# A change to a kernel

A Trainium2 kernel in raw Bass. Each change is traced through the code before it is run; then its result is given, and at the end why.

## The inputs

From the reference program:

~~~python
D_MODEL = 2048
BATCH = 1
SEQ = 512
DEPTH = 1
DEC_BATCH = 8
DEC_SEQ = 4
PAST_LEN = 2048
PAGE_SIZE = 128
N_HEADS = 8
HEAD_DIM = 128
ATTN_WIDTH = N_HEADS * HEAD_DIM
N_KV_HEADS = 2
GROUP = N_HEADS // N_KV_HEADS
KV_WIDTH = N_KV_HEADS * HEAD_DIM
IDX_HEADS = 16
IDX_DIM = 64
TOPK_MAX = 256
QBLOCK = 128
ROPE_THETA = 10000.0
CONV_WIDTH = D_MODEL - ATTN_WIDTH
CONV_KERNEL = 31
D_FF = -(-8 * D_MODEL // (3 * 256)) * 256
EPS = 1e-6
SPLIT_SIZES = (ATTN_WIDTH, KV_WIDTH, KV_WIDTH, IDX_HEADS * IDX_DIM, IDX_DIM, IDX_HEADS, 2 * CONV_WIDTH)
IN_WIDTH = sum(SPLIT_SIZES)
kernel_name = 'dsa_conformer_hybrid_step'
_gather_rows = jax.vmap(lambda rows, idx: rows[idx])
_drawn_inputs = setup_inputs
def setup_inputs(seed: int = 0) -> dict:
    key = jax.random.key(seed)
    ks = jax.random.split(key, 20)
    f32 = jnp.float32
    n_pages = PAST_LEN // PAGE_SIZE
    n_pool = (DEC_BATCH * n_pages * 5) // 4
    def nrm(k, shape, s):
        return jax.random.normal(k, shape, f32) * s
    page_table = jax.random.permutation(ks[6], n_pool)[:DEC_BATCH * n_pages].reshape(DEC_BATCH, n_pages).astype(jnp.int32)
    return {
        'x_prompt': nrm(ks[0], (BATCH, SEQ, D_MODEL), 1.0),
        'x_sample': nrm(ks[1], (DEC_BATCH, DEC_SEQ, D_MODEL), 1.0),
        'cache_k': nrm(ks[2], (DEPTH, n_pool, PAGE_SIZE, N_KV_HEADS, HEAD_DIM), 1.0),
        'cache_v': nrm(ks[3], (DEPTH, n_pool, PAGE_SIZE, N_KV_HEADS, HEAD_DIM), 1.0),
        'cache_idx_k': nrm(ks[4], (DEPTH, n_pool, PAGE_SIZE, IDX_DIM), 1.0),
        'state_conv': nrm(ks[5], (DEPTH, DEC_BATCH, CONV_KERNEL - 1, CONV_WIDTH), 0.5),
        'page_table': page_table,
        'norm_attn': 1.0 + nrm(ks[7], (DEPTH, D_MODEL), 0.05),
        'w_in': nrm(ks[8], (DEPTH, D_MODEL, IN_WIDTH), D_MODEL ** -0.5),
        'conv_dw': nrm(ks[9], (DEPTH, CONV_KERNEL, CONV_WIDTH), CONV_KERNEL ** -0.5),
        'conv_dw_bias': nrm(ks[10], (DEPTH, CONV_WIDTH), 0.02),
        'conv_ln_g': 1.0 + nrm(ks[11], (DEPTH, CONV_WIDTH), 0.05),
        'conv_ln_b': nrm(ks[12], (DEPTH, CONV_WIDTH), 0.02),
        'w_out': nrm(ks[13], (DEPTH, D_MODEL, D_MODEL), D_MODEL ** -0.5),
        'norm_ffn': 1.0 + nrm(ks[14], (DEPTH, D_MODEL), 0.05),
        'w_gate': nrm(ks[15], (DEPTH, D_MODEL, D_FF), D_MODEL ** -0.5),
        'w_up': nrm(ks[16], (DEPTH, D_MODEL, D_FF), D_MODEL ** -0.5),
        'w_down': nrm(ks[17], (DEPTH, D_FF, D_MODEL), D_FF ** -0.5),
        'norm_final': 1.0 + nrm(ks[18], (D_MODEL,), 0.05),
    }
def setup_inputs(seed=0):
    import zlib
    import numpy as np
    out = dict(_drawn_inputs(seed))
    spreads = {}
    factors = {'conv_dw_bias': 3.185, 'conv_ln_b': 6.484}
    for name, (base, spread) in spreads.items():
        noise = np.random.default_rng([zlib.crc32(name.encode()), seed]).standard_normal(out[name].shape)
        drawn = base * np.exp(spread * noise) if base else spread * noise
        out[name] = __import__('jax').numpy.asarray(drawn.astype(out[name].dtype))
    for name, factor in factors.items():
        out[name] = (out[name] * factor).astype(out[name].dtype)
    return out
~~~

## The kernel

This version passes the check below. Parts that the changes do not touch are left out, as marked.

~~~python
from contextlib import ExitStack, contextmanager
import numpy as np
import concourse.bass as bass
from concourse import mybir
F32 = mybir.dt.float32
F32R = mybir.dt.float32r
BF16 = mybir.dt.bfloat16
I32 = mybir.dt.int32
ALU = mybir.AluOpType
ACT = mybir.ActivationFunctionType
AX = mybir.AxisListType
P = 128
D = 2048
SEQ = 512
B, T = 8, 4
NS = B * T
NT = SEQ + NS
HALF = NT // 2
KT = D // P
NH, NKV, HD = 8, 2, 128
GRP = NH // NKV
IH, ID = 16, 64
PAST, PAGE = 2048, 128
NPG = PAST // PAGE
CW_, CK = 1024, 31
CT = CW_ // P
DFF = 5632
EPS = 1e-6
KP_, KS_ = min(256, SEQ // 4), min(256, (PAST + T) // 4)
INVALID, TAKEN, MASKED = -3.0e38, -3.3e38, -1.0e30
ISCALE = float(ID) ** -0.5 * float(IH) ** -0.5
ASCALE = float(HD) ** -0.5
COL_Q, COL_K, COL_V, COL_QI, COL_KI = 0, 1024, 1280, 1536, 2560
COL_U = COL_KI + ID + IH
KIW = ID + IH
EARLY = 3
LATE = 8
NA = 10
ND = CK - NA
CN = ND + 1
RING = 4
IB = 4
SLOTS = 4
SPP = 2
UK = 8
CH, CJ = 4, 11
DK = (6, 5)
P_QI = 0
P_U = P_QI + 4
P_Q = P_U + 8
P_K = P_Q + 4
P_V = P_K + 1
P_OUT = P_V + 1
P_FFN = P_OUT + KT // 2
P_CH = CJ + KT // 2
P_ALL = P_FFN + CH * P_CH
M_U, M_OUT, M_ALL = 2 * P_U + 1, 2 * P_OUT + 1, 2 * P_ALL + 1
NCONST = 13
NSK = PAST + NS
SW = [P * (i + 1) for i in range(4)]
SO = [0, 0, 256, 640]
BO = [0, 128, 384, 768]
class Unit:
    def __init__(self, p, q):
        self.n = 4 * p + 2 + q
        self.slot = (2 + q) % RING
        self.fill = p + (2 + q) // RING + 1
        self.first = isinstance(p, int) and self.n < RING
class Chain:
    def __init__(self, eng, sem):
        self.eng, self.sem, self.n, self.reg = eng, sem, 0, 0
    def link(self, ins):
        ins.then_inc(self.sem, 1)
        self.n += 1
        self.eng.wait_ge(self.sem, self.n + self.reg)
    @contextmanager
    def loop(self, start, end, per):
        n0 = self.n
        with self.eng.Fori(start, end) as i:
            self.reg = per * (i - start)
            yield i
        assert self.n == n0 + per
        self.n, self.reg = n0 + per * (end - start), 0
def build(nc, a, o):
    with ExitStack() as ctx:
        def sem(name):
            return ctx.enter_context(nc.semaphore(name))
        base = -(-nc.sbuf_base // 32) * 32
        ctx.enter_context(nc.sbuf_tensor("fence", [P, 53194], F32))
        def at(name, shape, dt, offset):
            return nc.alloc_sbuf_tensor_at(name, shape, dt, offset=base + offset)
# ... lines 92 to 97 left out
        ident = at("ident", [P, P], F32, C0)
# ... lines 99 to 103 left out
        S0 = C0 + 2816
        qT = at("qT", [P, 8, NT], F32, S0)
        kT = at("kT", [P, NKV, NT], F32, S0 + 17408)
        vN = at("vN", [P, 5, 256], F32, S0 + 21760)
# ... lines 108 to 117 left out
        R0 = S0 + 62656
# ... lines 119 to 138 left out
        gbuf = at("gbuf", [P, SEQ + CK - 1 + B * (CK - 1 + T)], F32, R0)
# ... lines 140 to 145 left out
        cout = at("cout", [CK - 1 + NS, CW_], F32, S0 + 26880)
        tapS = at("tapS", [P, B, T, CK], F32, S0 + 17408)
        y2 = at("y2", [P, SEQ], F32, S0 + 21760)
        tap = at("tap", [P, 2, SEQ], F32, S0 + 49728)
        vT = at("vT", [P, NKV, NT], F32, S0 + 49728)
        kN = at("kN", [P, 5, 256], F32, S0 + 38848)
        mu = at("mu", [P, NT], F32, S0 + 21760)
        rl = at("rl", [P, NT], F32, S0 + 23936)
        sq = at("sq", [P, 2, NT], F32, S0 + 49728)
        pP = at("pP", [P, 3, SEQ], F32, S0 + 36672)
        pPT = at("pPT", [P, 2, 4, P], F32, S0 + 42816)
        pages = at("pages", [P, SLOTS, 4, 256], F32, R0)
        kpT = at("kpT", [P, 2, NKV, 512], F32, R0 + 16384)
        pS = at("pS", [P, NSK], F32, S0 + 36672)
        pST = at("pST", [P, 17, P], F32, S0 + 44992)
        h = at("h", [P, KT, NT], F32, S0)
        hidh = at("hidh", [P, CJ, NT], F32R, S0 + 34816)
        hidl = at("hidl", [P, CJ, NT], F32R, S0 + 58752)
        gt = at("gt", [P, NT], F32, S0 + 82688)
# ... lines 165 to 173 left out
        page = at("page", [P, B * NPG], I32, S0 + 35904)[64:65, :]
        m8 = at("m8", [P, 4, 8], F32, S0 + 36416)
        ps = ctx.enter_context(nc.psum_tensor("ps", [P, 8, 512], F32))
        s_raw = [sem(f"s_raw{i}") for i in range(RING)]
        s_hi, s_lo = sem("s_hi"), sem("s_lo")
        s_mm = sem("s_mm")
        s_ev = sem("s_ev")
        s_proj = sem("s_proj")
        s_const, s_cst = sem("s_const"), sem("s_cst")
        s_ct, s_cc = sem("s_ct"), sem("s_cc")
        s_xn = [sem("s_xn0"), sem("s_xn1")]
        s_xt, s_xe, s_xg, s_xh, s_xl = sem("s_xt"), sem("s_xe"), sem("s_xg"), sem("s_xh"), sem("s_xl")
        s_ssq = sem("s_ssq")
        s_sp = [sem("s_sp0"), sem("s_sp1")]
        s_rs, s_rd, s_rb, s_tab = sem("s_rs"), sem("s_rd"), sem("s_rb"), sem("s_tab")
        s_dve, s_pool = sem("s_dve"), sem("s_pool")
        s_wt, s_wtc = sem("s_wt"), sem("s_wtc")
        s_is, s_ir, s_ia = sem("s_is"), sem("s_ir"), sem("s_ia")
# ... lines 192 to 198 left out
        s_sg, s_conv, s_tg, s_tt, s_co = sem("s_sg"), sem("s_conv"), sem("s_tg"), sem("s_tt"), sem("s_co")
# ... lines 200 to 205 left out
                                                           ("l1", "yc", "sqd", "sqm", "l2", "sd", "yn", "yh"))
        s_mu, s_rl, s_ysl = sem("s_mu"), sem("s_rl"), sem("s_ysl")
        s_mix = sem("s_mix")
        s_qp = sem("s_qp")
        s_s, s_nm, s_p, s_pn, s_pt, s_pc, s_o, s_oh, s_ol = (sem("s_" + x) for x in
                                                             ("s", "nm", "p", "pn", "pt", "pc", "o", "oh", "ol"))
        s_pg = [sem(f"s_pg{i}") for i in range(SLOTS)]
        s_pgp = [sem(f"s_pgp{i}") for i in range(SLOTS)]
        s_chunk = sem("s_chunk")
        s_kca, s_kcd, s_ks = sem("s_kca"), sem("s_kcd"), sem("s_ks")
        s_gb, s_gm, s_gp, s_gn, s_gt, s_gc, s_gh, s_gl = (sem("s_g" + x) for x in "bmpntchl")
        s_xr = [sem("s_xr0"), sem("s_xr1")]
        s_h, s_sqh, s_sqs = sem("s_h"), sem("s_sqh"), sem("s_sqs")
        s_r2, s_r2s, s_r2d = sem("s_r2"), sem("s_r2s"), sem("s_r2d")
        s_n2h, s_n2 = sem("s_n2h"), sem("s_n2")
        s_silu, s_hm, s_hh, s_hid = sem("s_silu"), sem("s_hm"), sem("s_hh"), sem("s_hid")
        s_gf, s_yt, s_ys, s_yd = (sem("s_" + x) for x in ("gf", "yt", "ys", "yd"))
# ... lines 223 to 234 left out
        kc = a["cache_k"][0].rearrange("n s k d -> n s (k d)")
        vc = a["cache_v"][0].rearrange("n s k d -> n s (k d)")
        ic = a["cache_idx_k"][0]
        NPOOL = ic.shape[0]
        block = ctx.enter_context(nc.Block())
        def halves(ap):
            return ap.rearrange("p (h n) -> p h n", h=2)
        def tile_of(buf, j):
            return buf[:, bass.ds(j, 1), :].rearrange("p a (h n) -> p (a h) n", h=2)
        def acc(slot, p0=0, p1=P):
            return ps[p0:p1, 2 * slot:2 * slot + 2, 0:HALF]
        flat = ps[:, :, :].rearrange("p b n -> p (b n)")
        score_row = flat[:, 0:NSK]
        gs = gbuf[:, SEQ + CK - 1:].rearrange("p (b s) -> p b s", b=B)
        def row_banks(i):
            return flat[0:tok[i], D * (i % 2):D * (i % 2) + D]
        def pv_bank(kv):
            return ps[:, (7, 4)[kv], 0:4 * GRP * T].rearrange("p (b g t) -> p g b t", b=4, g=GRP)
        def mixed(x, kv, g):
            c0 = SEQ + 4 * T * g
            return x[:, GRP * kv:GRP * kv + GRP, c0:c0 + 4 * T].rearrange("p g (b t) -> p g b t", b=4)
        def rows_out(eng, dst, src, last, width, sem_done):
            eng.copy(dst[:, 0:4, :], src.rearrange("p (i d) -> p i d", i=4))
            eng.copy(dst[0:NS, 4, :], last).then_inc(sem_done, 1)
        def store_rows(eng, prompt, sample, src, sem_done):
            eng.dma_start(prompt.rearrange("(i p) d -> p i d", p=P), src[:, 0:4, :]).then_inc(sem_done, 16)
            eng.dma_start(sample, src[0:NS, 4, :]).then_inc(sem_done, 16)
        def index_pages(eng, b, g0, g1, landed):
            if b >= IB:
                eng.wait_ge(s_it, 2 * (b - IB + 1))
            with eng.Fori(g0, g1) as g:
                pg = eng.value_load(page[0:1, bass.ds(b * NPG + g, 1)], min_val=0, max_val=NPOOL - 1)
                eng.dma_start(idxN[:, b % IB, bass.ds(g, 1), :].rearrange("p a d -> p (a d)"),
                              ic[bass.ds(pg, 1), :, :].rearrange("a s d -> (a s) d")).then_inc(landed[b % IB], 16)
        def page_chunks(eng, k0, k1, landed):
            def chunks(src, n, p0, first):
                for s in range(SLOTS):
                    if not first:
                        eng.wait_ge(s_chunk, n + s - SLOTS + 1)
                    for k in range(k0, k1):
                        pg = eng.value_load(page[0:1, bass.ds(p0 + 4 * s + k, 1)], min_val=0, max_val=NPOOL - 1)
                        eng.dma_start(pages[:, s, k, :], src[bass.ds(pg, 1), :, :].rearrange("a s d -> (a s) d")
                                      ).then_inc(landed[s], 16)
            eng.wait_ge(s_page, 16)
            eng.wait_ge(s_mix, CT)
            for g in range(2):
                for v, src in enumerate((kc, vc)):
                    first = g == 0 and v == 0
                    if first:
                        chunks(src, 0, 0, True)
                    with eng.Fori(1 if first else 0, 16 // SLOTS) as r:
                        chunks(src, 32 * g + 16 * v + SLOTS * r, 64 * g + 4 * SLOTS * r, False)
        @block.sync
        def _(sp):
            def load(u, src, k=UK, cols=P):
                if not u.first:
                    sp.wait_ge(s_lo, u.n - RING + 1)
                sp.dma_start(raw[:, u.slot, 0:k, 0:cols], src).then_inc(s_raw[u.slot], 16)
            def col(w, c, hf):
                return w[:, UK * hf:UK * hf + UK, bass.ds(c, P)]
# ... lines 295 to 309 left out
            def conv_input(i):
                for q in range(4):
                    load(Unit(P_U + i, q), col(w_in, COL_U + P * i + CW_ * (q // 2), q % 2))
# ... lines 313 to 320 left out
                    load(Unit(P_Q + i, q), col(w_in, COL_Q + 256 * i + P * (q // 2), q % 2))
            for q in range(8):
                load(Unit(P_K, q), col(w_in, COL_K + P * (q // 2), q % 2))
            def residual(i, s):
                sp.dma_start(xTr[:, s, :], xT_dram[:, bass.ds(2 * i + s, 1), :].rearrange("p a n -> p (a n)")
                             ).then_inc(s_xr[s], 16)
            for q in range(4):
                load(Unit(P_OUT, q), col(w_out, P * (q // 2), q % 2))
            page_chunks(sp, 0, SPP, s_pg)
            sp.wait_ge(s_sp[0], 48)
            sp.wait_ge(s_sp[1], 32)
            sp.wait_ge(s_gl, 4)
            for s in range(2):
                residual(0, s)
            with sp.Fori(1, 8) as i:
                for q in range(4):
                    load(Unit(P_OUT + i, q), col(w_out, 256 * i + P * (q // 2), q % 2))
                    if q % 2:
                        sp.wait_ge(s_ev, M_OUT + 2 * i + q // 2 - 1)
                        residual(i, q // 2)
            with sp.Fori(0, CH) as c:
# ... lines 342 to 345 left out
                with sp.Fori(0, 8) as i:
                    for q in range(4):
                        hf = q % 2
                        load(Unit(p0 + CJ + i, q),
                             w_down[:, bass.ds(CJ * c + DK[0] * hf, DK[hf]), bass.ds(256 * i + P * (q // 2), P)],
                             k=DK[hf])
            sp.wait_ge(s_mm, 2 * M_ALL)
            sp.dma_start(gfb[:, :], a["norm_final"].partition_broadcast(P)).then_inc(s_gf, 16)
            for i in range(5):
# ... lines 355 to 364 left out
        def _(pool):
# ... lines 366 to 404 left out
            def low(u):
                pool.wait_ge(s_hi, u.n + 1)
                nc.gpsimd.tensor_tensor(wlo[:, u.slot, :, :], raw[:, u.slot, :, :], whi[:, u.slot, :, :].bitcast(F32),
                                        ALU.subtract).then_inc(s_lo, 1)
            def tap_sums(c, a0, a1):
                for k in range(max(a0, 1), a1):
                    n = (NA - 1) * c + k
                    pool.wait_ge(s_tap, NA * c + k + 1)
                    if k >= 2:
                        pool.wait_ge(s_add, n - 1)
                    nc.gpsimd.tensor_tensor(y2[:, :], y2[:, :], tap[:, (k - 1) % 2, :], ALU.add).then_inc(s_add, 1)
            def sampled_products(c):
                pool.wait_ge(s_tg, c + 1)
                if not (isinstance(c, int) and c == 0):
                    pool.wait_ge(s_ssum, 2 * c)
                for t in range(T):
                    nc.gpsimd.tensor_tensor(tapS[:, :, t, :], gs[:, :, t:t + CK], cw[:, bass.ds(c, 1), :].to_broadcast(
                        [P, B, CK]), ALU.mult).then_inc(s_smul, 1)
# ... lines 423 to 425 left out
            def conv_step(i):
                for q in range(4):
                    if q == 0:
                        sampled_products(i - 1)
                    tap_sums(i - 1, NA * q // 4, NA * (q + 1) // 4)
                    low(Unit(P_U + i, 4 + q))
# ... lines 432 to 438 left out
            def lows(p):
                for q in range(4):
                    low(Unit(p, 4 + q))
# ... lines 442 to 446 left out
            pool.wait_ge(s_rl, 1)
            for c in range(CT):
                nc.gpsimd.tensor_tensor(y[:, c, :], y[:, c, :], rl[:, :], ALU.mult).then_inc(s_yn, 1)
            with pool.Fori(P_Q + 3, P_OUT) as p:
                lows(p)
            pool.wait_ge(s_nc, 2)
            store_rows(pool, o["k_prompt"][0, 0].rearrange("s k d -> s (k d)"),
# ... lines 454 to 459 left out
        def _(act):
            def hi(u, cols=P):
                act.wait_ge(s_raw[u.slot], 16 * u.fill)
                if not u.first:
                    act.wait_ge(s_mm, u.n - RING + 1)
                nc.scalar.copy(whi[:, u.slot, :, 0:cols], raw[:, u.slot, :, 0:cols]).then_inc(s_hi, 1)
            def x_high(n):
                i, kb = divmod(n, 4)
                act.wait_ge(s_xg, n + 1)
                nc.scalar.copy(xhi[:, 4 * kb:4 * kb + 4, P * i:P * i + tok[i]], xg[:, n % 2, :, 0:tok[i]]
                               ).then_inc(s_xh, 1)
            act.wait_ge(s_ct, 1)
            nc.scalar.copy(vec[:, :], ps[:, 0, 0:56]).then_inc(s_cc, 1)
            nc.scalar.copy(cw[:, :, :], ps[:, 1, 0:CT * CK].rearrange("p (c k) -> p c k", c=CT)).then_inc(s_cc, 1)
            for i in range(5):
# ... lines 475 to 497 left out
            def hi4(p):
                for q in range(4):
                    hi(Unit(p, 4 + q))
# ... lines 501 to 532 left out
            def sigmoid_gate(m):
                act.wait_ge(s_ev, m + 1)
                nc.scalar.activation(sg[:, :], sg[:, :], ACT.Sigmoid).then_inc(s_sg, 1)
            def state_rows(c):
                act.wait_ge(s_tt, c + 1)
                nc.scalar.copy(cout[:, bass.ds(c * P, P)], ps[0:CK - 1 + NS, 6, 0:P]).then_inc(s_co, 1)
            def tap_products(c, a0, a1):
                for k in range(a0, a1):
                    if k >= 3:
                        act.wait_ge(s_add, (NA - 1) * c + k - 2)
                    if k == 0:
                        dst = y2[:, :]
                    else:
                        dst = tap[:, (k - 1) % 2, :]
                    nc.scalar.activation(dst, gbuf[:, ND + k:ND + k + SEQ], ACT.Copy,
                                         scale=cw[:, bass.ds(c, 1), ND + k]).then_inc(s_tap, 1)
            def conv_highs(i):
                act.wait_ge(s_tg, i)
                if not (isinstance(i, int) and i == 1):
                    act.wait_ge(s_conv, CN * (i - 1))
                for q in range(4):
                    tap_products(i - 1, NA * q // 4, NA * (q + 1) // 4)
                    hi(Unit(P_U + i, 4 + q))
            def conv_step(i):
                conv_highs(i)
                sigmoid_gate(M_U + 2 * i + 1)
                state_rows(i - 1)
# ... lines 560 to 579 left out
                nc.scalar.activation(y[:, c, :], y[:, c, :], ACT.Silu, bias=vec[:, 48 + c:49 + c],
                                     scale=vec[:, 40 + c:41 + c]).then_inc(s_ysl, 1)
            hi4(P_K)
            hi(Unit(P_V, 4))
            hi(Unit(P_V, 5))
            act.wait_ge(s_nt, 2)
            rows_out(nc.scalar, kN, flat[:, 2048:3072], ps[0:NS, 6, 0:256], 256, s_nc)
            hi(Unit(P_V, 6))
            hi(Unit(P_V, 7))
            act.wait_ge(s_ysl, CT)
            act.wait_ge(s_mm, 2 * M_OUT)
            for c in range(CT):
                nc.scalar.copy(xhi[:, 8 + c, :], y[:, c, :]).then_inc(s_yh, 1)
                if c == 1:
                    act.wait_ge(s_nt, 3)
# ... lines 595 to 619 left out
            for g in range(2):
                for q in range(16 * g, 16 * g + 16):
                    act.wait_ge(s_chunk, 16 * g + q + 1)
                    if q >= 2:
                        act.wait_ge(s_ks, q - 1)
                    nc.scalar.copy(kpT[:, q % 2, 0, :], ps[:, 5, :]).then_inc(s_kca, 1)
                act.wait_ge(s_gm, g + 1)
                if g == 0:
# ... lines 628 to 632 left out
                for c in range(5):
# ... lines 634 to 638 left out
                            "p (k n) -> p k n", k=4)).then_inc(s_gc, 1)
                    else:
                        nc.scalar.copy(pST[0:NS, 16, :], ps[0:NS, 5, 0:P]).then_inc(s_gc, 1)
                act.wait_ge(s_chunk, 32 * g + 32)
                for kv in range(NKV):
                    nc.scalar.copy(mixed(xhi, kv, g), pv_bank(kv)).then_inc(s_gh, 1)
            def square(j):
                act.wait_ge(s_h, j + 1)
                act.wait_ge(s_sqs, j + 1)
                nc.scalar.activation(halves(sq2[:, :]), tile_of(h, j), ACT.Square).then_inc(s_sqh, 1)
            with act.Fori(0, 8) as i:
                for s in range(2):
                    hi(Unit(P_OUT + i, 4 + 2 * s))
                    hi(Unit(P_OUT + i, 5 + 2 * s))
                    square(2 * i + s)
            act.wait_ge(s_r2, 1)
            nc.scalar.activation(halves(rstd2[:, :]), ps[:, 4:6, 0:HALF], ACT.Sqrt, bias=stat[:, 0:1], scale=1.0 / D
                                 ).then_inc(s_r2s, 1)
            for k in range(KT):
                nc.scalar.copy(xhi[:, k, :], hg[:, k, :]).then_inc(s_n2h, 1)
            def ffn_act(c, last):
                p0 = P_FFN + P_CH * c
                with act.Fori(0, CJ) as j:
                    hi(Unit(p0 + j, 4))
                    hi(Unit(p0 + j, 5))
                    act.wait_ge(s_ev, 2 * p0 + 2 * j + 2)
                    nc.scalar.activation(gt[:, :], gt[:, :], ACT.Silu).then_inc(s_silu, 1)
                    hi(Unit(p0 + j, 6))
# ... lines 667 to 684 left out
        def _(dve):
            ve = nc.vector
            ch = Chain(dve, s_dve)
            def lo(u, cols=P):
                dve.wait_ge(s_hi, u.n + 1)
                ve.tensor_tensor(wlo[:, u.slot, :, 0:cols], raw[:, u.slot, :, 0:cols],
                                 whi[:, u.slot, :, 0:cols].bitcast(F32), ALU.subtract).then_inc(s_lo, 1)
            def x_low(n):
                i, kb = divmod(n, 4)
                dve.wait_ge(s_xh, n + 1)
                dst = (slice(None), slice(4 * kb, 4 * kb + 4), slice(P * i, P * i + tok[i]))
                ve.tensor_tensor(xlo[dst], xg[:, n % 2, :, 0:tok[i]], xhi[dst].bitcast(F32), ALU.subtract
                                 ).then_inc(s_xl, 1)
# ... lines 698 to 739 left out
            def rope(dst, slot, m, before, cos, sin, width):
                dve.wait_ge(s_proj, before)
                ve.tensor_tensor(dst, acc(slot), cos, ALU.mult)
                r = width // 2
                for p0 in range(0, P, r):
                    q0 = p0 + r if p0 // r % 2 == 0 else p0 - r
                    ins = ve.tensor_tensor(rt2[p0:p0 + r], acc(slot, q0, q0 + r), sin[p0:p0 + r], ALU.mult)
                ins.then_inc(s_ev, 1)
                dve.wait_ge(s_ev, m + 1)
                ve.tensor_tensor(dst, dst, rt2, ALU.add).then_inc(s_proj, 1)
            def pair(p, first, second, mid=None, lows=True):
                if lows:
                    lo(Unit(p, 4))
                    lo(Unit(p, 5))
                dve.wait_ge(s_mm, 4 * p + 4)
                first()
                if mid:
                    mid()
                if lows:
                    lo(Unit(p, 6))
                    lo(Unit(p, 7))
                dve.wait_ge(s_mm, 4 * p + 6)
                second()
            def rope_pair(p, dst, j, before, cos, sin, width, **more):
                pair(p, lambda: rope(tile_of(dst, j), 0, 2 * p + 1, before, cos, sin, width),
                     lambda: rope(tile_of(dst, j + 1), 1, 2 * p + 2, before + 1, cos, sin, width), **more)
# ... lines 766 to 800 left out
            def topk_waits(count):
                dve.wait_ge(s_topk, count)
                ve.tensor_copy(stat[:, 61:62], stat[:, 60:61])
# ... lines 804 to 821 left out
            ch.link(ve.tensor_tensor(scS[:, PAST:NSK], ps[0:NS, 4, 0:NS], tailm[:, :], ALU.add))
            ve.memset(gbuf[:, 0:CK - 1], 0.0).then_inc(s_xs, 1)
            def taps(c, k0, k1):
                yp = y[:, bass.ds(c, 1), 0:SEQ].rearrange("p a n -> p (a n)")
                for k in range(k0, k1):
                    wk = cw[:, bass.ds(c, 1), k]
                    if k == 0:
                        ve.tensor_scalar(yp, gbuf[:, 0:SEQ], wk, vec[:, bass.ds(32 + c, 1)], ALU.mult, ALU.add
                                         ).then_inc(s_conv, 1)
                    else:
                        dve.wait_ge(s_conv, CN * c + k)
                        ve.scalar_tensor_tensor(yp, gbuf[:, k:k + SEQ], wk, yp, ALU.mult, ALU.add).then_inc(s_conv, 1)
            def convolved(c):
                taps(c, ND // 2, ND)
                ys = y[:, bass.ds(c, 1), SEQ:NT].rearrange("p a n -> p (a n)")
                dve.wait_ge(s_smul, T * c + T)
                ve.reduce_sum(ys, tapS[:, :, :, :].rearrange("p b t k -> p (b t) k"), AX.X).then_inc(s_ssum, 1)
                dve.wait_ge(s_ssum, 2 * c + 1)
                ve.tensor_scalar(ys, ys, vec[:, bass.ds(32 + c, 1)], None, ALU.add).then_inc(s_ssum, 1)
                yp = y[:, bass.ds(c, 1), 0:SEQ].rearrange("p a n -> p (a n)")
                dve.wait_ge(s_conv, CN * c + ND)
                dve.wait_ge(s_add, (NA - 1) * c + NA - 1)
                ve.tensor_tensor(yp, yp, y2[:, :], ALU.add).then_inc(s_conv, 1)
            def gated(c):
                if not (isinstance(c, int) and c == 0):
                    dve.wait_ge(s_conv, CN * c)
                ve.tensor_copy(gs[:, :, 0:CK - 1], stT[:, bass.ds(c, 1), :].rearrange("p a (b s) -> p (a b) s", b=B))
                dve.wait_ge(s_sg, c + 1)
                ve.tensor_tensor(gbuf[:, CK - 1:CK - 1 + SEQ], ga[:, 0:SEQ], sg[:, 0:SEQ], ALU.mult)
                ch.link(ve.tensor_tensor(gs[:, :, CK - 1:], ga[:, SEQ:].rearrange("p (b t) -> p b t", b=B),
                                         sg[:, SEQ:].rearrange("p (b t) -> p b t", b=B), ALU.mult))
                if not (isinstance(c, int) and c == 0):
                    dve.wait_ge(s_tt, c)
                ve.tensor_copy(tg[:, 0:CK - 1], gbuf[:, SEQ:SEQ + CK - 1])
                ve.tensor_copy(tg[:, CK - 1:CK - 1 + NS].rearrange("p (b t) -> p b t", b=B), gs[:, :, CK - 1:]).then_inc(s_tg, 1)
            def plain(dst, slot):
                ve.tensor_tensor(dst, acc(slot), rs2, ALU.mult).then_inc(s_ev, 1)
            def topk_sample(rounds, base):
                with dve.Fori(0, rounds) as r:
                    topk_round(base + 2 * r)
            def topk_round(base):
                half_round(base, 0)
                half_round(base, 1)
            def half_round(base, n):
                if n % 2 == 0:
                    ve.max(m8[0:NS, 0, :], scS[:, :]).then_inc(s_topk, 1)
                else:
                    ve.match_replace(scS[:, :], m8[0:NS, 0, :], scS[:, :], TAKEN).then_inc(s_topk, 1)
                topk_waits(base + n + 1)
            def u_step(c, conv):
                pair(P_U + c, lambda: plain(halves(ga[:, :]), 0), lambda: plain(halves(sg[:, :]), 1),
                     mid=(lambda: taps(c - 1, 0, ND // 2)) if conv else None, lows=False)
                if conv:
                    convolved(c - 1)
                gated(c)
                topk_round(T0 + 2 * c)
# ... lines 878 to 950 left out
            for g in range(2):
                for q in range(16 * g, 16 * g + 16):
                    dve.wait_ge(s_chunk, 16 * g + q + 1)
                    if q >= 2:
                        dve.wait_ge(s_ks, q - 1)
                    ve.tensor_copy(kpT[:, q % 2, 1, :], ps[:, 6, :]).then_inc(s_kcd, 1)
                dve.wait_ge(s_gb, g + 1)
                ch.link(ve.reduce_max(stat[:, 34:35], score_row, AX.X))
                ve.tensor_scalar(stat[:, 32:33], stat[:, 34:35], -ASCALE, None, ALU.mult).then_inc(s_gm, 1)
                dve.wait_ge(s_gp, g + 1)
                ch.link(ve.reciprocal(stat[:, 33:34], stat[:, 33:34]))
                ve.tensor_scalar(pS[:, :], pS[:, :], stat[:, 33:34], None, ALU.mult).then_inc(s_gn, 1)
                for kv in range(NKV):
                    dve.wait_ge(s_gh, 2 * g + kv + 1)
                    ve.tensor_tensor(mixed(xlo, kv, g), pv_bank(kv), mixed(xhi, kv, g).bitcast(F32),
                                     ALU.subtract).then_inc(s_gl, 1)
            ve.memset(sqa[:, :], 0.0).then_inc(s_sqs, 1)
            dve.wait_ge(s_sqs, 1)
            def residual(j, s, count):
                dve.wait_ge(s_xr[s], count)
                ve.tensor_tensor(tile_of(h, j), acc(s), halves(xTr[:, s, :]), ALU.add).then_inc(s_ev, 1)
                dve.wait_ge(s_ev, M_OUT + j + 1)
                ve.tensor_scalar(tile_of(hg, j), tile_of(h, j), vec[:, bass.ds(16 + j, 1)], None, ALU.mult
                                 ).then_inc(s_h, 1)
                dve.wait_ge(s_sqh, j + 1)
                ve.tensor_tensor(sqa[:, :], sqa[:, :], sq2[:, :], ALU.add).then_inc(s_sqs, 1)
                dve.wait_ge(s_sqs, j + 2)
            dve.wait_ge(s_lo, 4 * P_OUT + 6)
            with dve.Fori(0, 8) as i:
                pair(P_OUT + i, lambda: residual(2 * i, 0, 16 * i + 16), lambda: residual(2 * i + 1, 1, 16 * i + 16))
            for k in range(KT):
                dve.wait_ge(s_n2h, k + 1)
                ve.tensor_tensor(xlo[:, k, :], hg[:, k, :], xhi[:, k, :].bitcast(F32), ALU.subtract).then_inc(s_n2, 1)
            dve.wait_ge(s_r2s, 1)
            ch.link(ve.reciprocal(rstd2[:, :], rstd2[:, :]))
            r22 = halves(rstd2[:, :])
            def ffn_dve(c, last):
                p0 = P_FFN + P_CH * c
                def up(j):
                    ve.tensor_tensor(halves(ut[:, :]), acc(1), r22, ALU.mult).then_inc(s_ev, 1)
                    dve.wait_ge(s_ev, 2 * (p0 + j) + 3)
                    dve.wait_ge(s_silu, CJ * c + j + 1)
                    ve.tensor_tensor(ut[:, :], ut[:, :], gt[:, :], ALU.mult).then_inc(s_hm, 1)
                    dve.wait_ge(s_hh, CJ * c + j + 1)
                    ve.tensor_tensor(tile_of(hidl, j), halves(ut[:, :]), tile_of(hidh, j).bitcast(F32), ALU.subtract
                                     ).then_inc(s_hid, 1)
                    dve.wait_ge(s_hid, CJ * c + j + 1)
# ... lines 998 to 1001 left out
                def add(j, s):
                    ve.tensor_tensor(tile_of(h, j), acc(s), tile_of(h, j), ALU.add).then_inc(s_ev, 1)
# ... lines 1004 to 1021 left out
        def _(pe):
            te = nc.tensor
            def unit(u, slot, hf, k=UK, k0=0, cols=P, xh=xhi, xl=xlo):
                pe.wait_ge(s_lo, u.n + 1)
                for t in range(k):
                    for w, x in ((whi, xh), (whi, xl), (wlo, xh)):
                        for half in range(2):
                            ins = te.matmul(ps[0:cols, 2 * slot + half, 0:HALF], w[:, u.slot, t, 0:cols],
                                            x[:, k0 + t, HALF * half:HALF * half + HALF],
                                            start=(hf == 0 and t == 0 and w is whi and x is xh),
                                            stop=(hf == 1 and t == k - 1 and w is wlo))
                ins.then_inc(s_mm, 1)
            def tile(p, s):
                if not (isinstance(p, int) and p == 0 and s == 0):
                    pe.wait_ge(s_ev, 2 * p + s)
                for hf in range(2):
                    unit(Unit(p, 2 * s + hf), s, hf, k0=UK * hf)
            def pair(p):
                tile(p, 0)
                tile(p, 1)
# ... lines 1042 to 1092 left out
            def head_sum(n):
                b, c = divmod(n, 3)
                pe.wait_ge(s_dr, n + 1)
                if c < 2:
                    te.matmul(ps[0:2 * NS, c, :], wsel[:, b, :, :].rearrange("p r n -> p (r n)"), rel[:, n % 2, :],
                              start=(b == 0), stop=(b == B - 1)).then_inc(s_hs, 1)
                else:
                    te.matmul(ps[0:NS, 4, 0:NS], wsel[0:64, b, 0, :], rel[0:64, n % 2, 0:NS],
                              start=(b == 0), stop=(b == B - 1)).then_inc(s_hs, 1)
# ... lines 1102 to 1138 left out
            def new_state(c):
                pe.wait_ge(s_tg, c + 1)
                if not (isinstance(c, int) and c == 0):
                    pe.wait_ge(s_co, c)
                te.transpose(ps[:, 6, 0:P], tg[:, :], ident[:, :]).then_inc(s_tt, 1)
# ... lines 1144 to 1169 left out
            def in_rows(src):
                for i in range(5):
                    for kv in range(NKV):
                        r = tok[i]
                        ins = te.transpose(ps[0:r, 4 + i // 2, 256 * (i % 2) + P * kv:256 * (i % 2) + P * kv + P],
                                           src[:, kv, P * i:P * i + r], ident[:, :])
                ins.then_inc(s_nt, 1)
# ... lines 1177 to 1219 left out
            def keys(q):
                n = 32 * (q // 16) + q % 16
                pe.wait_ge(s_pg[n % SLOTS], 16 * SPP * (n // SLOTS + 1))
                pe.wait_ge(s_pgp[n % SLOTS], 16 * (4 - SPP) * (n // SLOTS + 1))
                if q >= 1:
                    pe.wait_ge(s_kca, q)
                    pe.wait_ge(s_kcd, q)
                for kv in range(NKV):
                    for k in range(4):
                        ins = te.transpose(ps[:, 5 + kv, P * k:P * k + P], pages[:, n % SLOTS, k, P * kv:P * kv + P],
                                           ident[:, :])
                ins.then_inc(s_chunk, 1)
            for g in range(2):
                if g == 1:
# ... lines 1234 to 1270 left out
                for j in range(16):
                    n = 32 * g + 16 + j
                    r0 = 32 * (j // 4)
                    pe.wait_ge(s_pg[n % SLOTS], 16 * SPP * (n // SLOTS + 1))
                    pe.wait_ge(s_pgp[n % SLOTS], 16 * (4 - SPP) * (n // SLOTS + 1))
                    for k in range(4):
                        for kv in range(NKV):
                            ins = te.matmul(ps[:, (7, 4)[kv], 16 * (j // 4):16 * (j // 4) + 16],
                                            pages[:, n % SLOTS, k, P * kv:P * kv + P],
                                            pST[:, 4 * (j % 4) + k, r0 + 16 * kv:r0 + 16 * kv + 16],
                                            start=(j % 4 == 0 and k == 0), stop=False, skip_group_check=True)
                    if j % 4 == 3:
                        for kv in range(NKV):
                            ins = te.matmul(ps[:, (7, 4)[kv], 16 * (j // 4):16 * (j // 4) + 16],
                                            vN[0:NS, 4, P * kv:P * kv + P],
                                            pST[0:NS, 16, r0 + 16 * kv:r0 + 16 * kv + 16],
                                            start=False, stop=True, skip_group_check=True)
                    ins.then_inc(s_chunk, 1)
            pe.wait_ge(s_gl, 4)
            pe.wait_ge(s_mix, CT)
            with pe.Fori(0, 8) as i:
                pair(P_OUT + i)
            pe.wait_ge(s_sqs, KT + 1)
            for half in range(2):
                ins = te.matmul(ps[:, 4 + half, 0:HALF], ones[:, :], sqa[:, HALF * half:HALF * half + HALF],
                                start=True, stop=True)
            ins.then_inc(s_r2, 1)
            pe.wait_ge(s_n2, KT)
            def ffn_pe(c):
                p0 = P_FFN + P_CH * c
                with pe.Fori(0, CJ) as j:
                    pair(p0 + j)
                with pe.Fori(0, 8) as i:
                    for s in range(2):
                        pe.wait_ge(s_ev, 2 * (p0 + CJ + i) + s)
                        for hf in range(2):
                            pe.wait_ge(s_hid, CJ * c + (DK[0] if hf == 0 else CJ))
                            unit(Unit(p0 + CJ + i, 2 * s + hf), s, hf, k=DK[hf], k0=DK[0] * hf, xh=hidh, xl=hidl)
            with pe.Fori(0, CH) as c:
# ... lines 1310 to 1319 left out
_INS = ['x_prompt', 'x_sample', 'cache_k', 'cache_v', 'cache_idx_k', 'state_conv', 'page_table', 'norm_attn', 'w_in',
        'conv_dw', 'conv_dw_bias', 'conv_ln_g', 'conv_ln_b', 'w_out', 'norm_ffn', 'w_gate', 'w_up', 'w_down',
        'norm_final']
_OUTS = [('y_prompt', (1, SEQ, D)), ('y_sample', (B, T, D)), ('k_prompt', (1, 1, SEQ, NKV, HD)),
# ... lines 1324 to 1326 left out
def constants():
    f32 = np.float32
    pos = np.concatenate([np.arange(SEQ), np.tile(PAST + np.arange(T), B)]).astype(f32)
# ... lines 1330 to 1350 left out
def kernel(**inputs):
# ... lines 1352 to 1355 left out
    for name, v in [(n, np.ascontiguousarray(inputs[n])) for n in _INS] + list(constants().items()):
        arrays[f"in_{name}"] = v
        a[name] = nc.dram_tensor(f"in_{name}", v.shape, mybir.dt.from_np(v.dtype), kind="ExternalInput").ap()
    for name, shape in _OUTS:
        o[name] = nc.dram_tensor(f"out_{name}", shape, F32, kind="ExternalOutput").ap()
    a['xT_dram'] = nc.dram_tensor("xT_dram", (D, NT), F32, kind="Internal").ap()
# ... lines 1362 to 1365 left out
~~~

## The check

Each version is built for the chip and then run in the instruction-level simulator with its race detector on. The run must end, and the outputs must be finite and agree with the reference within bounds. A version can fail by a data race, a semaphore race, a deadlock, NaN or inf, wrong values, a read of memory that it has not written, or a refusal by the build. The simulator fills memory that was never written with NaN and refuses most reads of bytes that still belong to an earlier tile.

## Change 1, to the kernel above

~~~diff
--- before.py
+++ after.py
@@ -37,10 +37,10 @@
 LATE = 8
 NA = 10
 ND = CK - NA
-CN = ND + 1
+CN = ND + 2
 RING = 4
 IB = 4
-SLOTS = 4
+SLOTS, RSLOTS = 16, 12
 SPP = 2
 UK = 8
 CH, CJ = 4, 11
@@ -146,6 +146,7 @@
         cout = at("cout", [CK - 1 + NS, CW_], F32, S0 + 26880)
         tapS = at("tapS", [P, B, T, CK], F32, S0 + 17408)
         y2 = at("y2", [P, SEQ], F32, S0 + 21760)
+        y3 = at("y3", [P, SEQ], F32, S0 + 23936)
         tap = at("tap", [P, 2, SEQ], F32, S0 + 49728)
         vT = at("vT", [P, NKV, NT], F32, S0 + 49728)
         kN = at("kN", [P, 5, 256], F32, S0 + 38848)
@@ -154,10 +155,12 @@
         sq = at("sq", [P, 2, NT], F32, S0 + 49728)
         pP = at("pP", [P, 3, SEQ], F32, S0 + 36672)
         pPT = at("pPT", [P, 2, 4, P], F32, S0 + 42816)
-        pages = at("pages", [P, SLOTS, 4, 256], F32, R0)
+        ring_pages = at("ring_pages", [P, RSLOTS, 4, 256], F32, 0)
+        own_pages = at("own_pages", [P, SLOTS - RSLOTS, 4, 256], F32, R0)
         kpT = at("kpT", [P, 2, NKV, 512], F32, R0 + 16384)
         pS = at("pS", [P, NSK], F32, S0 + 36672)
         pST = at("pST", [P, 17, P], F32, S0 + 44992)
+        oS = at("oS", [P, 256], F32, S0 + 36672)
         h = at("h", [P, KT, NT], F32, S0)
         hidh = at("hidh", [P, CJ, NT], F32R, S0 + 34816)
         hidl = at("hidl", [P, CJ, NT], F32R, S0 + 58752)
@@ -179,13 +182,13 @@
         s_mm = sem("s_mm")
         s_ev = sem("s_ev")
         s_proj = sem("s_proj")
-        s_const, s_cst = sem("s_const"), sem("s_cst")
+        s_const = sem("s_const")
         s_ct, s_cc = sem("s_ct"), sem("s_cc")
         s_xn = [sem("s_xn0"), sem("s_xn1")]
         s_xt, s_xe, s_xg, s_xh, s_xl = sem("s_xt"), sem("s_xe"), sem("s_xg"), sem("s_xh"), sem("s_xl")
         s_ssq = sem("s_ssq")
         s_sp = [sem("s_sp0"), sem("s_sp1")]
-        s_rs, s_rd, s_rb, s_tab = sem("s_rs"), sem("s_rd"), sem("s_rb"), sem("s_tab")
+        s_rs, s_rd, s_rb = sem("s_rs"), sem("s_rd"), sem("s_rb")
         s_dve, s_pool = sem("s_dve"), sem("s_pool")
         s_wt, s_wtc = sem("s_wt"), sem("s_wtc")
         s_is, s_ir, s_ia = sem("s_is"), sem("s_ir"), sem("s_ia")
@@ -206,6 +209,7 @@
                                                            ("l1", "yc", "sqd", "sqm", "l2", "sd", "yn", "yh"))
         s_mu, s_rl, s_ysl = sem("s_mu"), sem("s_rl"), sem("s_ysl")
         s_mix = sem("s_mix")
+        s_os, s_ot = sem("s_os"), sem("s_ot")
         s_qp = sem("s_qp")
         s_s, s_nm, s_p, s_pn, s_pt, s_pc, s_o, s_oh, s_ol = (sem("s_" + x) for x in
                                                              ("s", "nm", "p", "pn", "pt", "pc", "o", "oh", "ol"))
@@ -216,7 +220,7 @@
         s_gb, s_gm, s_gp, s_gn, s_gt, s_gc, s_gh, s_gl = (sem("s_g" + x) for x in "bmpntchl")
         s_xr = [sem("s_xr0"), sem("s_xr1")]
         s_h, s_sqh, s_sqs = sem("s_h"), sem("s_sqh"), sem("s_sqs")
-        s_r2, s_r2s, s_r2d = sem("s_r2"), sem("s_r2s"), sem("s_r2d")
+        s_r2, s_r2s = sem("s_r2"), sem("s_r2s")
         s_n2h, s_n2 = sem("s_n2h"), sem("s_n2")
         s_silu, s_hm, s_hh, s_hid = sem("s_silu"), sem("s_hm"), sem("s_hh"), sem("s_hid")
         s_gf, s_yt, s_ys, s_yd = (sem("s_" + x) for x in ("gf", "yt", "ys", "yd"))
@@ -249,7 +253,8 @@
         def row_banks(i):
             return flat[0:tok[i], D * (i % 2):D * (i % 2) + D]
         def pv_bank(kv):
-            return ps[:, (7, 4)[kv], 0:4 * GRP * T].rearrange("p (b g t) -> p g b t", b=4, g=GRP)
+            rows = ps[:, 4, P * kv:P * kv + P].rearrange("p (b v g t) -> p b v g t", b=4, v=NKV, g=GRP)
+            return rows[:, :, kv, :, :].rearrange("p b g t -> p g b t")
         def mixed(x, kv, g):
             c0 = SEQ + 4 * T * g
             return x[:, GRP * kv:GRP * kv + GRP, c0:c0 + 4 * T].rearrange("p g (b t) -> p g b t", b=4)
@@ -266,24 +271,24 @@
                 pg = eng.value_load(page[0:1, bass.ds(b * NPG + g, 1)], min_val=0, max_val=NPOOL - 1)
                 eng.dma_start(idxN[:, b % IB, bass.ds(g, 1), :].rearrange("p a d -> p (a d)"),
                               ic[bass.ds(pg, 1), :, :].rearrange("a s d -> (a s) d")).then_inc(landed[b % IB], 16)
+        def page_slot(n):
+            s = n % SLOTS
+            return ring_pages[:, s, :, :] if s < RSLOTS else own_pages[:, s - RSLOTS, :, :]
         def page_chunks(eng, k0, k1, landed):
-            def chunks(src, n, p0, first):
-                for s in range(SLOTS):
-                    if not first:
-                        eng.wait_ge(s_chunk, n + s - SLOTS + 1)
-                    for k in range(k0, k1):
-                        pg = eng.value_load(page[0:1, bass.ds(p0 + 4 * s + k, 1)], min_val=0, max_val=NPOOL - 1)
-                        eng.dma_start(pages[:, s, k, :], src[bass.ds(pg, 1), :, :].rearrange("a s d -> (a s) d")
-                                      ).then_inc(landed[s], 16)
             eng.wait_ge(s_page, 16)
-            eng.wait_ge(s_mix, CT)
-            for g in range(2):
-                for v, src in enumerate((kc, vc)):
-                    first = g == 0 and v == 0
-                    if first:
-                        chunks(src, 0, 0, True)
-                    with eng.Fori(1 if first else 0, 16 // SLOTS) as r:
-                        chunks(src, 32 * g + 16 * v + SLOTS * r, 64 * g + 4 * SLOTS * r, False)
+            eng.wait_ge(s_mm, 2 * M_OUT)
+            for n in range(64):
+                g, v, s = n // 32, n // 16 % 2, n % SLOTS
+                if n == RSLOTS:
+                    eng.wait_ge(s_mix, CT)
+                if n >= SLOTS:
+                    eng.wait_ge(s_chunk, n - SLOTS + 1)
+                for k in range(k0, k1):
+                    at0 = 64 * g + 4 * (n % 16) + k
+                    pg = eng.value_load(page[0:1, at0:at0 + 1], min_val=0, max_val=NPOOL - 1)
+                    eng.dma_start(page_slot(n)[:, k, :],
+                                  (kc, vc)[v][bass.ds(pg, 1), :, :].rearrange("a s d -> (a s) d")
+                                  ).then_inc(landed[s], 16)
         @block.sync
         def _(sp):
             def load(u, src, k=UK, cols=P):
@@ -321,12 +326,13 @@
                     load(Unit(P_Q + i, q), col(w_in, COL_Q + 256 * i + P * (q // 2), q % 2))
             for q in range(8):
                 load(Unit(P_K, q), col(w_in, COL_K + P * (q // 2), q % 2))
+            page_chunks(sp, 0, SPP, s_pg)
             def residual(i, s):
                 sp.dma_start(xTr[:, s, :], xT_dram[:, bass.ds(2 * i + s, 1), :].rearrange("p a n -> p (a n)")
                              ).then_inc(s_xr[s], 16)
+            sp.wait_ge(s_chunk, 64 - SLOTS + RSLOTS)
             for q in range(4):
                 load(Unit(P_OUT, q), col(w_out, P * (q // 2), q % 2))
-            page_chunks(sp, 0, SPP, s_pg)
             sp.wait_ge(s_sp[0], 48)
             sp.wait_ge(s_sp[1], 32)
             sp.wait_ge(s_gl, 4)
@@ -447,7 +453,7 @@
             pool.wait_ge(s_rl, 1)
             for c in range(CT):
                 nc.gpsimd.tensor_tensor(y[:, c, :], y[:, c, :], rl[:, :], ALU.mult).then_inc(s_yn, 1)
-            with pool.Fori(P_Q + 3, P_OUT) as p:
+            with pool.Fori(P_Q + 3, P_V) as p:
                 lows(p)
             pool.wait_ge(s_nc, 2)
             store_rows(pool, o["k_prompt"][0, 0].rearrange("s k d -> s (k d)"),
@@ -580,12 +586,8 @@
                 nc.scalar.activation(y[:, c, :], y[:, c, :], ACT.Silu, bias=vec[:, 48 + c:49 + c],
                                      scale=vec[:, 40 + c:41 + c]).then_inc(s_ysl, 1)
             hi4(P_K)
-            hi(Unit(P_V, 4))
-            hi(Unit(P_V, 5))
             act.wait_ge(s_nt, 2)
             rows_out(nc.scalar, kN, flat[:, 2048:3072], ps[0:NS, 6, 0:256], 256, s_nc)
-            hi(Unit(P_V, 6))
-            hi(Unit(P_V, 7))
             act.wait_ge(s_ysl, CT)
             act.wait_ge(s_mm, 2 * M_OUT)
             for c in range(CT):
@@ -639,7 +641,11 @@
                             "p (k n) -> p k n", k=4)).then_inc(s_gc, 1)
                     else:
                         nc.scalar.copy(pST[0:NS, 16, :], ps[0:NS, 5, 0:P]).then_inc(s_gc, 1)
+                if g == 1:
+                    hi4(P_V)
                 act.wait_ge(s_chunk, 32 * g + 32)
+                nc.scalar.copy(oS[:, :], ps[:, 7, 0:256]).then_inc(s_os, 1)
+                act.wait_ge(s_ot, g + 1)
                 for kv in range(NKV):
                     nc.scalar.copy(mixed(xhi, kv, g), pv_bank(kv)).then_inc(s_gh, 1)
             def square(j):
@@ -828,9 +834,13 @@
                     if k == 0:
                         ve.tensor_scalar(yp, gbuf[:, 0:SEQ], wk, vec[:, bass.ds(32 + c, 1)], ALU.mult, ALU.add
                                          ).then_inc(s_conv, 1)
+                    elif k == 1:
+                        ve.tensor_scalar(y3[:, :], gbuf[:, 1:1 + SEQ], wk, None, ALU.mult).then_inc(s_conv, 1)
                     else:
-                        dve.wait_ge(s_conv, CN * c + k)
-                        ve.scalar_tensor_tensor(yp, gbuf[:, k:k + SEQ], wk, yp, ALU.mult, ALU.add).then_inc(s_conv, 1)
+                        dst = y3[:, :] if k % 2 else yp
+                        dve.wait_ge(s_conv, CN * c + k - 1)
+                        ve.scalar_tensor_tensor(dst, gbuf[:, k:k + SEQ], wk, dst, ALU.mult, ALU.add
+                                                ).then_inc(s_conv, 1)
             def convolved(c):
                 taps(c, ND // 2, ND)
                 ys = y[:, bass.ds(c, 1), SEQ:NT].rearrange("p a n -> p (a n)")
@@ -840,6 +850,8 @@
                 ve.tensor_scalar(ys, ys, vec[:, bass.ds(32 + c, 1)], None, ALU.add).then_inc(s_ssum, 1)
                 yp = y[:, bass.ds(c, 1), 0:SEQ].rearrange("p a n -> p (a n)")
                 dve.wait_ge(s_conv, CN * c + ND)
+                ve.tensor_tensor(yp, yp, y3[:, :], ALU.add).then_inc(s_conv, 1)
+                dve.wait_ge(s_conv, CN * c + ND + 1)
                 dve.wait_ge(s_add, (NA - 1) * c + NA - 1)
                 ve.tensor_tensor(yp, yp, y2[:, :], ALU.add).then_inc(s_conv, 1)
             def gated(c):
@@ -960,6 +972,10 @@
                 dve.wait_ge(s_gp, g + 1)
                 ch.link(ve.reciprocal(stat[:, 33:34], stat[:, 33:34]))
                 ve.tensor_scalar(pS[:, :], pS[:, :], stat[:, 33:34], None, ALU.mult).then_inc(s_gn, 1)
+                if g == 1:
+                    dve.wait_ge(s_lo, 4 * P_V + 6)
+                    for q in range(4):
+                        lo(Unit(P_V, 4 + q))
                 for kv in range(NKV):
                     dve.wait_ge(s_gh, 2 * g + kv + 1)
                     ve.tensor_tensor(mixed(xlo, kv, g), pv_bank(kv), mixed(xhi, kv, g).bitcast(F32),
@@ -975,7 +991,6 @@
                 dve.wait_ge(s_sqh, j + 1)
                 ve.tensor_tensor(sqa[:, :], sqa[:, :], sq2[:, :], ALU.add).then_inc(s_sqs, 1)
                 dve.wait_ge(s_sqs, j + 2)
-            dve.wait_ge(s_lo, 4 * P_OUT + 6)
             with dve.Fori(0, 8) as i:
                 pair(P_OUT + i, lambda: residual(2 * i, 0, 16 * i + 16), lambda: residual(2 * i + 1, 1, 16 * i + 16))
             for k in range(KT):
@@ -1226,7 +1241,7 @@
                     pe.wait_ge(s_kcd, q)
                 for kv in range(NKV):
                     for k in range(4):
-                        ins = te.transpose(ps[:, 5 + kv, P * k:P * k + P], pages[:, n % SLOTS, k, P * kv:P * kv + P],
+                        ins = te.transpose(ps[:, 5 + kv, P * k:P * k + P], page_slot(n)[:, k, P * kv:P * kv + P],
                                            ident[:, :])
                 ins.then_inc(s_chunk, 1)
             for g in range(2):
@@ -1274,18 +1289,17 @@
                     pe.wait_ge(s_pg[n % SLOTS], 16 * SPP * (n // SLOTS + 1))
                     pe.wait_ge(s_pgp[n % SLOTS], 16 * (4 - SPP) * (n // SLOTS + 1))
                     for k in range(4):
-                        for kv in range(NKV):
-                            ins = te.matmul(ps[:, (7, 4)[kv], 16 * (j // 4):16 * (j // 4) + 16],
-                                            pages[:, n % SLOTS, k, P * kv:P * kv + P],
-                                            pST[:, 4 * (j % 4) + k, r0 + 16 * kv:r0 + 16 * kv + 16],
-                                            start=(j % 4 == 0 and k == 0), stop=False, skip_group_check=True)
+                        ins = te.matmul(ps[r0:r0 + 32, 7, 0:256], pST[:, 4 * (j % 4) + k, r0:r0 + 32],
+                                        page_slot(n)[:, k, :], start=(j % 4 == 0 and k == 0), stop=False,
+                                        skip_group_check=True)
                     if j % 4 == 3:
-                        for kv in range(NKV):
-                            ins = te.matmul(ps[:, (7, 4)[kv], 16 * (j // 4):16 * (j // 4) + 16],
-                                            vN[0:NS, 4, P * kv:P * kv + P],
-                                            pST[0:NS, 16, r0 + 16 * kv:r0 + 16 * kv + 16],
-                                            start=False, stop=True, skip_group_check=True)
+                        ins = te.matmul(ps[r0:r0 + 32, 7, 0:256], pST[0:NS, 16, r0:r0 + 32], vN[0:NS, 4, :],
+                                        start=False, stop=True, skip_group_check=True)
                     ins.then_inc(s_chunk, 1)
+                pe.wait_ge(s_os, g + 1)
+                for kv in range(NKV):
+                    ins = te.transpose(ps[:, 4, P * kv:P * kv + P], oS[:, P * kv:P * kv + P], ident[:, :])
+                ins.then_inc(s_ot, 1)
             pe.wait_ge(s_gl, 4)
             pe.wait_ge(s_mix, CT)
             with pe.Fori(0, 8) as i:
~~~

### Trace

1. Hunks in order.
- `CN` 22 to 23. `SLOTS` 4 to 16, `RSLOTS` 12.
- New `y3` at S0+23936, `oS` at S0+36672. `ring_pages` sits at offset 0 (12 slots, 49152 B per partition) and `own_pages` at R0 (4 slots).
- `s_cst`, `s_tab`, `s_r2d` removed. `s_os`, `s_ot` added. `s_pg` and `s_pgp` grow to 16 each.
- `pv_bank` now reads bank 4.
- `page_chunks` is unrolled in Python over 64 chunks, with new waits on `s_mm`, `s_mix`, `s_chunk`.
- SP runs `page_chunks` before the `P_OUT` loads, which wait for `s_chunk >= 60`.
- Pool's `lows` loop ends at `P_V`. ACT's `hi(P_V, 4..7)` and the matching `lo` calls move into the g == 1 step.
- DVE taps alternate between `yp` and `y3`, and one more add follows.
- PE's PV matmul swaps its operands and writes `ps[r0:r0+32, 7, 0:256]`. Two transposes of `oS` go to bank 4.

2. Semaphore count. The growth is 24 + 2 − 3 = 23. The printed declarations come to under 100 after the change, against 256 per core in the Trainium skill, "Trainium Kernel Development and Optimization". Any use of the three removed names would lie in left-out lines. None is used in the printed code.

3. Ring aliasing. P_V = 17, P_OUT = 18, M_OUT = 37. `ring_pages` has 49152 B, which equals three buffers of RING × UK × 128 × 4 = 16384 B. The declarations of `raw`, `whi` and `wlo` are left out.
- Do page DMAs overwrite live weights? They wait for `s_mm >= 74`. Unit(P_OUT,0).n = 74, so units 0..73 have all been consumed by the PE. Each of those units waited on its `s_lo`, which waited on its `s_hi`.
- Do later weight writes hit live pages? SP waits for `s_chunk >= 60`, so chunks 0..59 are done. Chunk 59 is slot 11, the last ring slot of the final round. Chunks 60..63 use `own_pages`.
- `hi` waits on `s_raw`, and `lo` waits on `s_hi`, so `whi` and `wlo` writes also follow chunk 59. Both directions are ordered.

4. Chunk waits. n = 0..11 need only `s_mm`. n = 12 adds `s_mix >= CT`, which was the old guard of R0. n = 16 waits for `s_chunk >= 1`, n = 40 for 25, n = 63 for 48. The PE counts `16*SPP*(n//16+1)` match two DMAs per queue per slot per round. A slot's next round is issued only after the PE consumed the previous one, so each count has one meaning.

5. Is there a cycle through the moved units 76..79 (Unit(P_V,4) has n = 68+2+4 = 74, so the range is 74..77)? The range is 74..77, the same units as the SP loads Unit(P_OUT,0..3).
- ACT runs `hi4(P_V)` after its g = 1 `pST` copies. Of ACT's work, the PE needs only those copies to run chunks 48..59 once their pages have landed, so `s_chunk` reaches 60.
- SP's load waits for `s_lo >= 71..74`, and ACT's `hi` waits for `s_mm >= 71..74`. All are met earlier.
- DVE waits for `s_lo >= 74`. Pool's last trip is p = 16, giving n = 70..73. DVE then produces 75..78.
- DVE's next wait, `s_gh >= 3`, follows ACT's `hi4` in ACT order. No cycle forms.
- The removed `s_lo >= 78` wait is replaced by DVE producing those counts itself.

6. Convolution. ND = 21. The increments per channel are 21 taps + 2 adds = 23 = CN.
- Tap k waits for CN·c + k − 1, meaning tap k−2 is done. That tap wrote the same destination: k = 2 waits 1 (tap 0, `yp`), k = 3 waits 2 (tap 1, `y3`), k = 20 waits 19.
- The `y3` add waits 21, the `y2` add waits 22. Tap 1 writes `y3` before any read of it.
- Tap 1 of channel c+1 overwrites `y3`. `gated` waits for `s_conv >= CN*c` first, which covers both adds.
- `y3` spans 23936..25984. It clears `y2` (ends 23808) and `cout` (starts 26880), but overlaps `rl` and `vN`. Those are later phases, and their writers are left out.

7. PV product. `pST[:, ., r0:r0+32]` is K = 128 keys by 32 rows ordered (v, g, t). The moving operand is 256 wide, so the output is [32, 256] in one bank. `start` at j%4 == 0 clears only quadrant r0, according to the Trainium skill, "PSUM — Partial Sum Buffer". The four groups are sequential and in separate quadrants.
After the transpose, the columns of block kv are (b, v, g, t), and `rows[:, :, kv]` picks the matching heads. The values agree with the old layout.

8. Output start partition. j//4 runs 0..3, so r0 = 0, 32, 64, 96. Is a matmul output at partition 96 legal?
- The Trainium skill, "TensorE: Matmul & The Clock Gate", lists tile positions 0/32/64/96 and measures a 4×4 packing. The same text also marks quadrant 3 of the xbus column mapping as a hardware bug, not supported, and measures column tiling with only 3 tiles.
- The old printed matmuls all start at partition 0. Among the printed lines this is a new operand form, with K = 128 and column tile 96. The text conflicts, so the risk stays open. The explicit rule allows it.

9. `oS` and PSUM ordering.
- `oS` aliases `pS`. The last readers of `pS` are PE transposes that precede the PV matmuls. ACT writes `oS` after `s_chunk >= 32g+32`, when those are complete.
- The g = 1 exp rewrites `pS` after ACT waited for `s_ot >= 1`.
- Bank 7 is read by ACT after the last matmul. The g = 1 writes follow the PE's `s_os >= 1` wait.
- Bank 4 lies in `score_row` (column 2048 onward). The new transposes wait for `s_os`, which ACT raises after its exp and `pST` copies. DVE's `reduce_max` came before, through `s_gm`.
- ACT's kv = 1 copy and DVE's kv = 0 subtract now both read bank 4. DVE waits only for `s_gh >= 2g+1`, which ACT's first copy raises. ACT's second copy, `pv_bank(1)`, has no wait on `s_gl`. Before the change these were banks 7 and 4, so they never met. Now two engines can touch bank 4 on all quadrants at once.
- The PSUM text cited in step 7 states that ScalarE-read with VectorE-read collides, even on disjoint columns. No printed line orders this pair.

10. Unrolled `value_load`. Each queue now issues 128 static loads. The Trainium skill does not say how registers are reclaimed, and the printed lines do not decide it.

11. Weighing. The ring reuse, the unit counts and the convolution chain close. The build risks in steps 8 and 10 would be met first, but neither is established. The bank-4 pair in step 9 is unordered on every schedule, already at g = 0: ACT reads `pv_bank(1)` while DVE reads `pv_bank(0)`. Whether the detector flags read against read is less certain. The build risks together with the register growth remain a close second. The forecast is a PSUM bank conflict.

Verdict before the run: it fails with a data race (chance of passing: 30 in 100).

### Result

The version failed with a data race.

~~~text
PsumBankConflict: PSUM bank conflict (core 0): DVE READ(ps) and the earlier Activation READ(ps) both use PSUM bank 4, partitions 0-31, and nothing orders them: the earlier instruction is Activation instruction #442 and engine DVE is only synchronized with Activation instructions through #441.
Prior Instruction I-5919 : ACT TensorCopy out=[dt.float32r@xhi_52_set+2688:[[8704, 128], [544, 4], [1, 16]]] in=[dt.float32@ps_set+2192:[[4096, 128], [4, 4], [32, 4], [1, 4]]]  update:S[s_gh]++1
Current Instruction I-7710 : DVE TensorTensor wait:S[s_gh]>=1 out=[dt.float32r@xlo_53_set+512:[[8704, 128], [544, 4], [1, 16]]] in=[dt.float32@ps_set+2048:[[4096, 128], [4, 4], [32, 4], [1, 4]], dt.float32@xhi_52_set+512:[[8704, 128], [544, 4], [1, 16]]] op=AluOpType.subtract  update:S[s_gl]++1
~~~

## Trying a fix

Step 9 found it: instruction #442 is ACT's `pv_bank(1)` copy, offset 2192, unordered with DVE's `pv_bank(0)` subtract, offset 2048, both bank 4. DVE's `s_gh>=1` covers only #441. The patch has both copies of the group counted before either subtract.

~~~diff
--- before.py
+++ after.py
@@ -978,5 +978,5 @@
                         lo(Unit(P_V, 4 + q))
                 for kv in range(NKV):
-                    dve.wait_ge(s_gh, 2 * g + kv + 1)
+                    dve.wait_ge(s_gh, 2 * g + NKV)
                     ve.tensor_tensor(mixed(xlo, kv, g), pv_bank(kv), mixed(xhi, kv, g).bitcast(F32),
                                      ALU.subtract).then_inc(s_gl, 1)
~~~

`s_gh` reaches 2 after the first group and 4 after the second, exactly the new thresholds. ACT waits for no subtract between its two copies, so no cycle forms. The same wait repeated for `kv` 1 is harmless. The main remaining risk is a hidden fault in group 1 or the moved `P_V` units, or left-out PE lines that reuse bank 4 without waiting for `s_gl`; the printed counts close, so passing is likelier. Chance of passing: 82 in 100.

The patched version passed the check.

The run confirms that both subtracts, at thresholds 2 and 4, now follow both ACT copies of their group; it tells nothing of the chip, where the patched version was not run. The patch cures the fault and keeps the whole change. It gives up only the overlap of DVE's first subtract with ACT's second copy. The forecast's risk about PE's reuse of bank 4 concerned left-out lines; the check reported no fault there.

## Why change 1 failed

The rule comes from the Trainium skill, "PSUM — Partial Sum Buffer": two engines may not use one bank and quadrant at once, even two readers on disjoint columns. Before the change DVE's waits on `s_gh` were the same, and `ps[:, (7, 4)[kv], ...]` kept the two reads in different banks.

On a chip, overlapping reads would raise the collision error and could return wrong data, as the skill measured; not run here.

The trace in hindsight. Step 9 decided it.

Step 2 is false in "come to under 100": the printed declarations total 122, still below 256. Step 5 opens with "units 76..79"; the range is 74..77, corrected in that step. Step 1 calls the waits of `page_chunks` on `s_mm`, `s_mix` and `s_chunk` new, but only the one on `s_mm` is: the other two stood in the old code. Step 4's "need only `s_mm`" leaves out `eng.wait_ge(s_page, 16)`, which still precedes every chunk.

The result settles step 11's doubt: the detector flags read against read. The build accepted step 8's output at partition 96 and step 10's 128 loads per queue, and the patched version keeps both. That settles nothing about the chip.

Step 3 inferred the offsets of `raw`, `whi` and `wlo` from left-out lines. Step 6 (`rl`, `vN` writers) and step 9 (readers of `pS`) also rested on left-out lines.

To carry over. When a change merges PSUM data from two banks into one, list each engine that reads or writes it and check that any two accesses by different engines to one bank and quadrant are ordered, in either direction. A wait per slice is not enough, even for two readers on disjoint columns.
